# A change to a kernel

A Trainium2 kernel in Tile. Each change is traced through the code before it is run; then its result is given, and at the end why.

## The inputs

From the reference program:

~~~python
D_MODEL = 1024
BATCH = 1
SEQ = 256
DEPTH = 2
GRID_W = 64
CTX_LEN = 256
N_MIXERS = 2
N_A_LAYERS = (DEPTH + 1) // 2
N_B_LAYERS = DEPTH // 2
N_DENSE_LAYERS = (DEPTH + 1) // 2
N_MOE_LAYERS = DEPTH // 2
EPS = 1e-6
NEG_BIG = -1e30
HG_HEADS = 8
HG_DK = 128
HG_DV = D_MODEL // HG_HEADS
HG_FDIM = HG_HEADS * HG_DK
HG_IN_DIM = 3 * HG_FDIM + 2 * D_MODEL
HG_CHUNK = 32
SW_HEADS = 16
SW_KV_HEADS = 4
SW_GROUP = SW_HEADS // SW_KV_HEADS
SW_HEAD_DIM = 64
SW_Q_DIM = SW_HEADS * SW_HEAD_DIM
SW_KV_DIM = SW_KV_HEADS * SW_HEAD_DIM
SW_WINDOW = 128
SW_BLOCK = 128
ROPE_THETA = 10000.0
D_FF = 2816
N_EXPERTS = 8
TOP_K = 2
D_EXPERT = 3584
kernel_name = 'hybrid_hgrn2_swa_moe_diffusion_trunk'
_drawn_inputs = setup_inputs
def setup_inputs(seed: int = 0) -> dict:
    key = jax.random.key(seed)
    ks = jax.random.split(key, 20)
    d = D_MODEL
    nrm = lambda k, shape, s: jax.random.normal(k, shape, jnp.float32) * s
    return {
        'x': nrm(ks[0], (BATCH, SEQ, d), 1.0),
        'c': nrm(ks[1], (BATCH, d), 1.0),
        'ctx': nrm(ks[2], (BATCH, CTX_LEN, d), 1.0),
        'c_ctx': nrm(ks[3], (d,), 1.0),
        'w_mod': nrm(ks[4], (DEPTH, d, 6 * d), 0.5 * d ** -0.5),
        'b_mod': nrm(ks[5], (DEPTH, 6 * d), 0.01),
        'hg_w_in': nrm(ks[6], (N_A_LAYERS, d, HG_IN_DIM), d ** -0.5),
        'hg_lb_logits': nrm(ks[7], (N_A_LAYERS, 2, HG_FDIM), 1.0),
        'hg_norm_w': 1.0 + nrm(ks[8], (N_A_LAYERS, HG_DV), 0.1),
        'hg_w_out': nrm(ks[9], (N_A_LAYERS, d, d), d ** -0.5),
        'sw_w_qkv': nrm(ks[10], (N_B_LAYERS, d, SW_Q_DIM + 2 * SW_KV_DIM), d ** -0.5),
        'sw_q_norm': 1.0 + nrm(ks[11], (N_B_LAYERS, SW_HEAD_DIM), 0.1),
        'sw_k_norm': 1.0 + nrm(ks[12], (N_B_LAYERS, SW_HEAD_DIM), 0.1),
        'sw_sink': nrm(ks[13], (N_B_LAYERS, SW_HEADS), 1.0),
        'sw_w_out': nrm(ks[14], (N_B_LAYERS, SW_Q_DIM, d), SW_Q_DIM ** -0.5),
        'ff_w_gate_up': nrm(ks[15], (N_DENSE_LAYERS, d, 2 * D_FF), d ** -0.5),
        'ff_w_down': nrm(ks[16], (N_DENSE_LAYERS, D_FF, d), D_FF ** -0.5),
        'moe_router': nrm(ks[17], (N_MOE_LAYERS, d, N_EXPERTS), d ** -0.5),
        'moe_w_gate_up': nrm(ks[18], (N_MOE_LAYERS, N_EXPERTS, d, 2 * D_EXPERT), d ** -0.5),
        'moe_w_down': nrm(ks[19], (N_MOE_LAYERS, N_EXPERTS, D_EXPERT, d), D_EXPERT ** -0.5),
    }
def setup_inputs(seed=0):
    import zlib
    import numpy as np
    out = dict(_drawn_inputs(seed))
    spreads = {}
    factors = {'sw_q_norm': 8.0, 'sw_k_norm': 8.0, 'sw_sink': 8.0}
    for name, (base, spread) in spreads.items():
        noise = np.random.default_rng([zlib.crc32(name.encode()), seed]).standard_normal(out[name].shape)
        drawn = base * np.exp(spread * noise) if base else spread * noise
        out[name] = jnp.asarray(drawn.astype(out[name].dtype))
    for name, factor in factors.items():
        out[name] = (out[name] * factor).astype(out[name].dtype)
    return out
~~~

## The kernel

This version passes the check below. Parts that the changes do not touch are left out, as marked.

~~~python
from contextlib import ExitStack
import numpy as np
import concourse.bass as bass
import concourse.tile as tile
from concourse import mybir
F32 = mybir.dt.float32
F32R = mybir.dt.float32r
I32 = mybir.dt.int32
U32 = mybir.dt.uint32
AF = mybir.ActivationFunctionType
ALU = mybir.AluOpType
AX = mybir.AxisListType
PSUM = bass.MemoryType.PSUM
P = 128
D = 1024
KB = D // P
NT = 512
NCTX = 256
EPS = 1e-6
HEADS = 8
LEVELS = (1, 2, 4, 8, 16, 32, 64)
FB = 22
SW_H = 16
NE = 8
DE = 3584
EB = DE // P
EC = DE // 512
BIG = 3.0e38
HALF = (slice(0, NCTX), slice(NCTX, NT))
PE_MOD1 = (10, 11)
DVE_MOD1 = tuple(c for c in range(24) if c // 2 not in PE_MOD1)
def view(ap, off, dims):
    return bass.AP(tensor=ap.tensor, offset=ap.offset + off, ap=[list(ap.ap[0])] + [list(d) for d in dims])
class Trunk:
    def __init__(self, tc, ctx, ins, out):
        self.tc, self.nc, self.ins, self.out, self.ctx = tc, tc.nc, ins, out, ctx
        self.const = ctx.enter_context(tc.tile_pool(name="const", bufs=1))
        self.stream = ctx.enter_context(tc.tile_pool(name="stream", bufs=2))
        self.psum = ctx.enter_context(ExitStack())
        self.resident = ctx.enter_context(ExitStack())
        self.xp, self.hp, self.work = (self.pool(self.resident, n, "right") for n in ("xp", "hp", "work"))
        self.slots = {"raw": [(self.stream, 4)], "whi": [(self.stream, 2)], "wlo": [(self.stream, 2)]}
        self.turn = {"raw": 0, "whi": 0, "wlo": 0}
    def pool(self, es, name, side=None):
        return es.enter_context(self.tc.tile_pool(name=name, bufs=1, side=side, reuse_waits="tile"))
    def banks(self, **tags):
        self.psum.close()
        self.ps = self.psum.enter_context(self.tc.tile_pool(name="ps", bufs=1, space=PSUM, reuse_waits="tile"))
        self.tags = tags
    def bank(self, tag):
        return self.ps.tile([P, NT], F32, name="ps_" + tag, tag=tag, bufs=self.tags[tag])
    def more(self, pool, **bufs):
        for tag, n in bufs.items():
            self.slots[tag].append((pool, n))
            self.turn[tag] = 0
    def slot(self, tag, dtype):
        at = self.turn[tag]
        self.turn[tag] = (at + 1) % sum(n for _, n in self.slots[tag])
        for pool, n in self.slots[tag]:
            if at < n:
                return pool.tile([P, 2048], dtype, name=tag, tag=tag, bufs=n)
            at -= n
    def fewer(self):
        for tag in self.slots:
            self.slots[tag] = self.slots[tag][:1]
            self.turn[tag] = 0
    def raw(self, src, n):
        t = self.slot("raw", F32)
        self.nc.sync.dma_start(t[:, :n], src)
        return t[:, :n]
    def split_into(self, hi, lo, x):
        self.nc.scalar.activation(hi, x, AF.Copy)
        self.nc.vector.tensor_tensor(lo, x, hi.bitcast(F32), op=ALU.subtract)
    def weights(self, src, n, pool=None):
        r = self.raw(src, n)
        if pool:
            hi, lo = (pool.tile([P, 2048], F32R, name=t, tag=t, bufs=2) for t in ("ohi", "olo"))
        else:
            hi, lo = self.slot("whi", F32R), self.slot("wlo", F32R)
        self.split_into(hi[:, :n], lo[:, :n], r)
        return hi[:, :n], lo[:, :n]
    def mm3(self, out, l, r, first, last):
        mm = self.nc.tensor.matmul
        mm(out, l[0], r[0], start=first, stop=False)
        mm(out, l[0], r[1], start=False, stop=False)
        mm(out, l[1], r[0], start=False, stop=last)
    def setup(self):
        nc = self.nc
        c = self.const
        self.ident = c.tile([P, P], F32, name="ident")
        nc.sync.dma_start(self.ident, self.ins["ident"])
        ct = c.tile([P, KB, 2], F32, name="ct")
        nc.sync.dma_start(ct, self.ins["cT"])
        self.x = self.xp.tile([P, KB, NT], F32, name="x")
        for d in range(0, KB, 4):
            nc.sync.dma_start(self.x[:, d:d + 4], self.ins["xT"][:, d:d + 4])
        self.bmod = c.tile([P, 2, 48], F32, name="bmod")
        nc.sync.dma_start(self.bmod, self.ins["bmod"])
        self.ones = c.tile([P, P], F32, name="ones")
        nc.vector.memset(self.ones, 1.0)
        self.cs = c.tile([P, KB, 32], F32, name="cs")
        nc.vector.memset(self.cs, 0.0)
        sg = c.tile([P, KB, 2], F32, name="sg")
        nc.scalar.activation(sg, ct, AF.Sigmoid)
        nc.vector.tensor_tensor(self.cs[:, :, 0:2], ct, sg, op=ALU.mult)
        self.warm = c.tile([P, 2], F32, name="warm")
        nc.vector.memset(self.warm, EPS)
        self.sqacc, self.rstd = [None, None], [None, None]
        self.h = [self.hp.tile([P, KB, NT], F32R, name=n) for n in ("hhi", "hlo")]
        self.mod = [c.tile([P, 48, 2], F32, name=f"mod{i}") for i in range(2)]
    def modulation(self, layer, cc, tag="a"):
        nc = self.nc
        part = self.bank(tag)
        for kh in range(2):
            w = self.raw(self.ins["wmod0"][cc, kh] if layer == 0 else self.ins["wmod1"][PE_MOD1.index(cc), kh], 2048).rearrange("p (k n) -> p k n", k=4)
            for j in range(4):
                nc.tensor.matmul(part[32 * j:32 * j + 32, :], self.cs[:, kh * 4 + j, :], w[:, j, :],
                                 start=(kh == 0), stop=(kh == 1), tile_position=(0, 32 * j))
        psb = self.work.tile([P, NT], F32, name="psb", tag="psb", bufs=2)
        nc.scalar.copy(psb, part)
        def finish():
            tr = self.bank(tag)
            for f in range(4):
                nc.tensor.transpose(tr[:, f * P:(f + 1) * P], psb[:, f * P:(f + 1) * P], self.ident)
            m = self.mod[layer][:, cc * 4:cc * 4 + 4, :]
            nc.vector.tensor_reduce(m, tr.rearrange("p (f j m) -> p f m j", f=4, j=4)[:, :, 0:2, :], axis=AX.X, op=ALU.add)
            self.modbias(layer, cc * 4, 4)
        return finish
    def modbias(self, layer, f, n):
        m = self.mod[layer][:, f:f + n, :]
        b = self.bmod[:, layer, f:f + n].unsqueeze(2).to_broadcast([P, n, 2])
        self.nc.vector.tensor_tensor(m, m, b, op=ALU.add)
        if f // 8 in (1, 4):
            self.nc.vector.tensor_scalar(m, m, 1.0, None, op0=ALU.add)
    def modulation1(self, n):
        nc = self.nc
        c = DVE_MOD1[n]
        w = self.raw(self.ins["wmod1t"][n], 2048).rearrange("p (b k) -> p b k", b=2)
        for b in range(2):
            for who in range(2):
                nc.vector.scalar_tensor_tensor(self.junk, w[:, b], 1.0, self.crow[:, who], op0=ALU.mult, op1=ALU.mult,
                                               accum_out=self.mod[1][:, 2 * c + b, who:who + 1])
        self.modbias(1, 2 * c, 2)
    def mcol(self, layer, part, d, who):
        return self.mod[layer][:, part * 8 + d, who:who + 1]
    def squares(self, d, s, first=0, last=KB - 1):
        nc = self.nc
        sq = self.norm_tile()
        if d == last:
            nc.scalar.activation(self.warm[:, 1:2], self.warm[:, 0:1], AF.Abs_reciprocal_sqrt)
        nc.scalar.activation(sq, self.x[:, d, HALF[s]], AF.Square)
        if d == first:
            self.sqacc[s] = sq
        else:
            nc.vector.tensor_tensor(self.sqacc[s], self.sqacc[s], sq, op=ALU.add)
    def normalizer(self, s):
        ssq = self.bank("c")[:, :256]
        self.nc.tensor.matmul(ssq, self.ones, self.sqacc[s], start=True, stop=True)
        self.rstd[s], ms, tmp = (self.norm_tile() for _ in range(3))
        self.rsqrt(self.rstd[s], ssq, 1.0 / D, ms, tmp)
    def norm_tile(self):
        return self.work.tile([P, 256], F32, name="norm", tag="norm", bufs=8)
    def rsqrt(self, out, x, scale, ms, tmp):
        nc = self.nc
        nc.scalar.activation(out, x, AF.Abs_reciprocal_sqrt, scale=scale, bias=self.warm[:, 0:1])
        nc.vector.tensor_scalar(ms, x, scale, EPS, op0=ALU.mult, op1=ALU.add)
        nc.vector.tensor_tensor(tmp, out, out, op=ALU.mult)
        nc.vector.scalar_tensor_tensor(tmp, tmp, -0.5, ms, op0=ALU.mult, op1=ALU.mult)
        nc.vector.scalar_tensor_tensor(out, tmp, 1.5, out, op0=ALU.add, op1=ALU.mult)
    def modulated(self, layer, part, s, emit=None, blocks=range(KB)):
        nc = self.nc
        hi, lo = self.h
# ... lines 173 to 182 left out
    def residual(self, layer, part, d, y, s):
        x = self.x[:, d, HALF[s]]
        self.nc.vector.scalar_tensor_tensor(x, y, self.mcol(layer, part, d, 1 - s), x, op0=ALU.mult, op1=ALU.add)
    def hgrn2(self):
        nc, ins = self.nc, self.ins
        with ExitStack() as es:
# ... lines 189 to 202 left out
            masks = hw.tile([P, 5, 32], mybir.dt.uint8, name="masks")
            nc.vector.tensor_copy(masks, self.raw(ins["masks"], 160).rearrange("p (l t) -> p l t", l=5))
            normw = hw.tile([P, P], F32, name="normw")
            nc.sync.dma_start(normw, ins["normw"])
            lg = hw.tile([P, 2, HEADS], F32, name="lg")
            nc.sync.dma_start(lg, ins["lb"])
            ex = hw.tile([P, 2, HEADS], F32, name="lex")
            lb = hw.tile([P, 2, HEADS], F32, name="lbd")
            om = hw.tile([P, 2, HEADS], F32, name="lom")
# ... lines 212 to 217 left out
            V, G = [None] * 4, [None] * 4
            def tok_major(src, c):
                acc = [self.bank("a") for _ in range(2)]
                w = [t.rearrange("p (k n) -> p k n", k=KB) for t in self.weights(src[c], 2048)]
                for i in range(4):
                    for k in range(KB):
                        self.mm3(acc[i // 2][:, i % 2 * 256:i % 2 * 256 + 256], [t[:, k, i * P:(i + 1) * P] for t in h],
                                 [t[:, k, :] for t in w], k == 0, k == KB - 1)
                return acc
            def begin():
                va = [self.bank(t) for t in "aabb"]
                V[0] = hw.tile([P, 4, 256], F32, name="V", tag="V", bufs=2)
# ... lines 230 to 247 left out
            def values(c):
                V[c] = hw.tile([P, 4, 256], F32, name="V", tag="V", bufs=2)
                for i, a in enumerate(tok_major(ins["wv"], c)):
                    nc.scalar.copy(V[c][:, 2 * i:2 * i + 2].rearrange("p a b -> p (a b)"), a)
            def out_gate(c):
                G[c] = hw.tile([P, 4, 256], F32, name="G", tag="G", bufs=4)
                for i, a in enumerate(tok_major(ins["wg"], c)):
                    sg = hw.tile([P, NT], F32, name="gsg", tag="sig", bufs=4)
                    nc.scalar.activation(sg, a, AF.Sigmoid)
                    nc.vector.tensor_tensor(sg, a, sg, op=ALU.mult)
                    nc.gpsimd.tensor_tensor(G[c][:, 2 * i:2 * i + 2].rearrange("p a (h v) -> p (a h) v", h=2),
                                            sg.rearrange("p (h v) -> p h v", h=4),
                                            normw.unsqueeze(1).to_broadcast([P, 4, P]), op=ALU.mult)
            def project(hd, khs=(0, 1), acc=None):
                acc = acc or [self.bank("a") for _ in range(3)]
                for kh in khs:
                    w = [t.rearrange("p (k n) -> p k n", k=4) for t in self.weights(ins["whead"][hd, kh], 1536)]
                    for k in range(4):
                        kk = kh * 4 + k
                        for j in range(3):
                            self.mm3(acc[j], [t[:, k, j * P:(j + 1) * P] for t in w], [t[:, kk, :] for t in h], kk == 0, kk == KB - 1)
                return acc
            def gates(hd, acc):
                q = hw.tile([P, NT], F32, name="q", tag="q", bufs=2)
                F = hw.tile([P, 2, NT], F32, name="F", tag="F", bufs=1)
                K = hw.tile([P, 2, NT], F32, name="K", tag="K", bufs=2)
                Q = hw.tile([P, 2, NT], F32, name="Q", tag="Q", bufs=2)
                sg = hw.tile([P, NT], F32, name="qsg", tag="sig", bufs=4)
                nc.scalar.activation(sg, acc[0], AF.Sigmoid)
                nc.vector.tensor_tensor(q, acc[0], sg, op=ALU.mult)
                for dr in range(2):
                    z = acc[1 + dr]
                    nc.scalar.activation(F[:, 1 - dr], z, AF.Sigmoid)
                    kg = hw.tile([P, NT], F32, name="ksg", tag="sig", bufs=4)
# ... lines 282 to 287 left out
                kk = hw.tile([P, NT], F32, name="kk", tag="sig", bufs=4)
                nc.gpsimd.tensor_tensor(kk, K[:, 0], K[:, 1], op=ALU.add)
                return q, kk, F, K, Q
            def levels(hd, q, kk, T, K, Q):
                S = hw.tile([P, 4, P], F32, name="S", tag="S", bufs=2)
                near = hw.tile([P, 4, 32], F32, name="near", tag="near", bufs=2)
                def blocks(keys, queries, m):
                    sp = self.bank("b")
                    for i in range(4):
                        for j in range(P // m):
                            nc.tensor.matmul(sp[m * j:m * j + m, i * m:(i + 1) * m], keys[:, i * P + m * j:i * P + m * j + m], queries(i, j),
                                             start=True, stop=True, tile_position=(0, m * j))
                    return sp[:, :4 * m].rearrange("p (i t) -> p i t", i=4)
                nc.scalar.copy(near, blocks(kk, lambda i, j: q[:, i * P + 32 * j:i * P + 32 * j + 32], 32))
                A, O = K[:, 0], K[:, 1]
                for li, b in enumerate(LEVELS):
# ... lines 304 to 310 left out
                    T2 = hw.tile([P, 2, L // 2], F32, name=f"T{2 * b}", tag=f"T{2 * b}", bufs=1)
                    nc.vector.tensor_tensor(T2, view(T, 0, [[L, 2], [2, nb]]), view(T, 1, [[L, 2], [2, nb]]), op=ALU.mult)
                    A2 = hw.tile([P, NT], F32, name="A", tag="A", bufs=2)
# ... lines 314 to 333 left out
                    A, T = A2, T2
                return S, T, (A, O)
            def states(hd, K, T):
                cols = slice(hd % 2 * P, hd % 2 * P + P)
                st = hw.tile([P, 2, 3, P], F32, name="st", tag="st", bufs=2)
                before = [{}, {}]
                for dr, order in ((0, (0, 1, 2, 3)), (1, (1, 0, 3, 2))):
# ... lines 341 to 344 left out
                    kt = hw.tile([P, 3 * P], F32, name="kt", tag="kt", bufs=1)
# ... lines 346 to 358 left out
            def readout(hd, S, Q, before):
# ... lines 360 to 370 left out
                ss = hw.tile([P, 4, 4], F32, name="ss", tag="ss", bufs=2)
                sq = hw.tile([P, NT], F32, name="osq", tag="sig", bufs=4)
# ... lines 373 to 379 left out
            def turn(hd):
                tp = self.bank("b")
                for i in range(4):
                    nc.tensor.transpose(tp[:, i * P:(i + 1) * P], G[hd // 2][:, i, hd % 2 * P:hd % 2 * P + P], self.ident)
                self.split_into(h[0][:, hd], h[1][:, hd], tp)
# ... lines 385 to 387 left out
            for hd in range(HEADS):
                S, T, K = levels(hd, *g)
                Q = g[4]
# ... lines 391 to 396 left out
                if hd in (1, 3, 6):
                    values(hd // 2 + 1 if hd < 6 else 3)
                if hd == HEADS - 1:
                    for i in range(HEADS - 2):
                        turn(i)
                before = states(hd, K, T)
                for f in done:
                    f()
                done = [self.modulation(0, 4 + hd)] if hd < 6 else []
                late.append((hd, S, Q, before))
                if hd != HEADS - 2:
# ... lines 408 to 411 left out
                turn(i)
    def outproj(self, src, layer, halves, ahead, at):
        with ExitStack() as es:
            ow = self.pool(es, "ow")
            w = [[t.rearrange("p (k n) -> p k n", k=KB) for t in self.weights(src[c], 2048, ow if c > 1 else None)] for c in range(4)]
            y = {}
            def take(d, s, ks):
                if ks[0] == 0:
                    y[d, s] = self.bank("a")[:, :256]
                for k in ks:
                    self.mm3(y[d, s], [t[:, k, d % 2 * P:d % 2 * P + P] for t in w[d // 2]], [t[:, k, at[s]] for t in self.h], k == 0, k == KB - 1)
                if ks[-1] == KB - 1:
                    self.residual(layer, 2, d, y[d, s], s)
                    self.squares(d, s)
            for d, s in ahead:
                take(d, s, range(KB - 2))
            for s in halves:
                for d in range(KB):
                    take(d, s, range(KB - 2, KB) if (d, s) in ahead else range(KB))
                yield s
    def dense(self):
        nc, ins = self.nc, self.ins
        with ExitStack() as es:
            self.banks(a=7, c=1)
            h = self.h
            for s in self.outproj(ins["hgout"], 0, (0, 1), [(d, 0) for d in range(4)] + [(0, 1)], HALF):
                if s == 0:
                    late = [self.modulation(0, cc) for cc in (10, 11)]
# ... lines 440 to 445 left out
            self.crow = fw.tile([P, 2, D], F32, name="crow")
            self.junk = fw.tile([P, D], F32, name="junk")
# ... lines 448 to 451 left out
            def products(gu, w, cols):
                for j in range(2):
                    for k in range(KB):
                        self.mm3(gu[j][:, cols], [t[:, k, j * P:(j + 1) * P] for t in w], [t[:, k, cols] for t in h], k == 0, k == KB - 1)
            def act(gu):
                sg = fw.tile([P, NT], F32, name="sg", tag="sg", bufs=2)
                nc.scalar.activation(sg, gu[0], AF.Silu)
                nc.vector.tensor_tensor(sg, gu[1], sg, op=ALU.mult)
                hi, lo = (fw.tile([P, NT], F32R, name=n, tag=n, bufs=12) for n in ("ahi", "alo"))
                self.split_into(hi, lo, sg)
                return hi, lo
            def chunk(f):
                return [t.rearrange("p (k n) -> p k n", k=KB) for t in self.weights(ins["ffgu"][f], 2048)]
            def down(g, acts):
                for c in range(4):
                    w = [t.rearrange("p (k n) -> p k n", k=KB) for t in self.weights(ins["ffd"][g, c], 2048)]
                    for j in range(2):
                        d = 2 * c + j
                        y = self.bank("a")
                        for k in range(KB):
                            self.mm3(y, [t[:, k, j * P:(j + 1) * P] for t in w], acts[k], k == 0, k == KB - 1)
                        for s in range(2):
                            self.residual(0, 5, d, y[:, HALF[s]], s)
            def last_down(acts):
                nb = len(acts)
                w = {}
                def take(c, s, first, last):
                    for j in range(2):
                        d = 2 * c + j
                        y = self.bank("a")[:, :256]
                        for k in range(nb):
                            self.mm3(y, [t[:, j * P:(j + 1) * P] for t in w[c][k]], [t[:, HALF[s]] for t in acts[k]], k == 0, k == nb - 1)
                        self.residual(0, 5, d, y, s)
                        self.squares(d, s, first, last)
                for c in range(4):
                    if c < 2:
                        r = self.raw(ins["ffd"][2, c][:, :nb * 256], nb * 256)
                        w[c] = []
                        for q in range(nb // 2):
                            hi, lo = (fw.tile([P, NT], F32R, name=n, tag=n, bufs=12) for n in ("ahi", "alo"))
# ... lines 492 to 525 left out
    def keys(self, s):
        for b in range(2):
            for k in range(KB):
                self.mm3(self.ka[b][:, HALF[s]], [t[:, k, b * P:(b + 1) * P] for t in self.kv[0]], [t[:, k, HALF[s]] for t in self.h], k == 0, k == KB - 1)
    def values(self, s):
        va = self.bank("a")
        for i in range(2):
            for k in range(KB):
                self.mm3(va[:, i * 256:(i + 1) * 256], [t[:, k, (2 * s + i) * P:(2 * s + i + 1) * P] for t in self.h],
                         [t[:, k, :] for t in self.kv[1]], k == 0, k == KB - 1)
        return va
    def attention(self):
        nc, ins = self.nc, self.ins
        with ExitStack() as es, ExitStack() as es_qk:
            h = self.h
            aw = self.pool(es, "aw")
            qk = self.pool(es_qk, "qk")
            cst = aw.tile([P, 4, 256], F32, name="cst")
            nc.sync.dma_start(cst, ins["attc"])
            cos, sin = cst[:, 0], cst[:, 1]
            perm, bd = cst[:, 2, :P], cst[:, 2, P:]
            cap = [cst[:, 3, :P], cst[:, 3, P:]]
            vec = aw.tile([P, 20], F32, name="vec")
            nc.sync.dma_start(vec, ins["attv"])
            qnw, knw, sink = vec[:, 0:1], vec[:, 1:2], vec[:, 4:20]
            nsink = aw.tile([P, 16], F32, name="nsink")
            nc.vector.tensor_scalar(nsink, sink, -1.0, None, op0=ALU.mult)
            def normed(ps, out, w, lat):
                n = NT
                raw = qk.tile([P, NT], F32, name="qkraw", tag="qkraw", bufs=2)
                sq = qk.tile([P, NT], F32, name="qksq", tag="qksq", bufs=2)
                for i, p in enumerate(ps):
                    m = n // len(ps)
                    nc.scalar.copy(raw[:, i * m:(i + 1) * m], p)
                    nc.scalar.activation(sq[:, i * m:(i + 1) * m], p, AF.Square)
                ss = self.bank("c")
                nc.tensor.matmul(ss, bd, sq, start=True, stop=True)
                rs = qk.tile([P, NT], F32, name="qkrs", tag="qkrs", bufs=2)
                ms = qk.tile([P, NT], F32, name="qkms", tag="qkms", bufs=2)
                self.rsqrt(rs, ss, 1.0 / 64, ms, sq)
                nc.vector.scalar_tensor_tensor(out, raw, w, rs, op0=ALU.mult, op1=ALU.mult)
                rot = self.bank("c")
                lo = lat[0]
                nc.tensor.matmul(rot[:, :n - lo], perm, out[:, lo:], start=True, stop=True)
                r = (n - lo) // 256
                c3, s3 = (t.unsqueeze(1).to_broadcast([P, r, 256]) for t in (cos, sin))
                o3 = out[:, lo:].rearrange("p (r n) -> p r n", r=r)
                t3 = sq[:, :n - lo].rearrange("p (r n) -> p r n", r=r)
                nc.vector.tensor_tensor(t3, rot[:, :n - lo].rearrange("p (r n) -> p r n", r=r), s3, op=ALU.mult)
                nc.gpsimd.tensor_tensor(o3, o3, c3, op=ALU.mult)
                nc.vector.tensor_tensor(o3, o3, t3, op=ALU.add)
            K = aw.tile([P, 2, NT], F32, name="K")
            V = aw.tile([P, 4, 256], F32, name="V")
            Q = aw.tile([P, KB, 256], F32, name="Q")
            self.keys(1)
            for b in range(2):
                normed([self.ka[b]], K[:, b], knw, (NCTX, NT))
            self.va.append(self.values(1))
            for s in range(2):
                nc.scalar.copy(V[:, 2 * s:2 * s + 2].rearrange("p a b -> p (a b)"), self.va[s])
            self.banks(a=4, t=2, c=2)
            def queries(c):
                w = [t.rearrange("p (k n) -> p k n", k=KB) for t in self.weights(ins["swq"][c], 2048)]
                acc = self.bank("a")
                for b in range(2):
                    for k in range(KB):
                        self.mm3(acc[:, b * 256:(b + 1) * 256], [t[:, k, b * P:(b + 1) * P] for t in w], [t[:, k, HALF[1]] for t in h], k == 0, k == KB - 1)
                normed([acc], Q[:, 2 * c:2 * c + 2].rearrange("p a b -> p (a b)"), qnw, (0, NT))
            def scores(j, i):
                out = []
                for half in range(2):
                    rows = slice(64 * half, 64 * half + 64)
                    hc = 2 * j + half
                    s = self.bank("a")
                    nc.tensor.matmul(s, Q[rows, j, i * P:(i + 1) * P], K[rows, j // 4, :], start=True, stop=True)
                    part = slice(NT - P, NT) if i == 0 else slice(NCTX, NCTX + P)
                    nc.vector.tensor_tensor(s[:, part], s[:, part], cap[i], op=ALU.min)
                    st = aw.tile([P, 8], F32, name="st", tag="st", bufs=6)
                    mx, nm, sm, es, rd = (st[:, q:q + 1] for q in range(5))
                    nc.vector.reduce_max(mx, s, axis=AX.X)
                    nc.vector.tensor_scalar(nm, mx, -0.125, nsink[:, hc:hc + 1], op0=ALU.mult, op1=ALU.min)
                    p = aw.tile([P, NT], F32, name="p", tag="p", bufs=5)
                    nc.scalar.activation(p, s, AF.Exp, bias=nm, scale=0.125, accum_out=sm)
                    nc.scalar.activation(es, sink[:, hc:hc + 1], AF.Exp, bias=nm)
                    nc.vector.tensor_tensor(rd, sm, es, op=ALU.add)
                    nc.vector.reciprocal(rd, rd)
                    nc.vector.tensor_scalar(p, p, rd, None, op0=ALU.mult)
                    out.append(p)
                return out
            def turned(ps):
                out = []
                for half, p in enumerate(ps):
                    tp = self.bank("t")
                    for t in range(4):
                        nc.tensor.transpose(tp[:, t * P:(t + 1) * P], p[:, t * P:(t + 1) * P], self.ident)
                    pt = aw.tile([P, NT], F32, name="pt", tag="pt", bufs=4)
                    nc.scalar.copy(pt, tp)
                    out.append(pt)
                return out
            ob = [None]
            def mix(j, i, pts):
                if i == 0:
                    ob[0] = self.bank("c")
                for t in range(4):
                    for half in range(2):
                        kv = 2 * (j // 4) + half
                        nc.tensor.matmul(ob[0][64 * half:64 * half + 64, i * P:(i + 1) * P], V[:, t, kv * 64:(kv + 1) * 64],
                                         pts[half][:, t * P:(t + 1) * P], start=(t == 0), stop=(t == 3), tile_position=(0, 64 * half))
                if i == 1:
                    self.split_into(h[0][:, j, HALF[0]], h[1][:, j, HALF[0]], ob[0][:, :256])
            units = [(j, i) for j in range(KB) for i in range(2)]
            soft, turn = {}, {}
            queries(0)
            for n in range(len(units) + 2):
                if n % 4 == 0 and n < 12:
                    queries(n // 4 + 1)
                if n in (2, 6):
                    self.modulation(1, PE_MOD1[n // 4], "t")()
                if n == 12:
                    es_qk.close()
                if n < len(units):
                    soft[n] = scores(*units[n])
                if 0 < n <= len(units):
                    turn[n - 1] = turned(soft.pop(n - 1))
                if n > 1:
                    mix(*units[n - 2], turn.pop(n - 2))
            for s in self.outproj(ins["swout"], 1, (1,), [(d, 1) for d in range(3)], (None, HALF[0])):
                pass
    def experts(self):
        nc, tc, ins = self.nc, self.tc, self.ins
        with ExitStack() as es:
            self.banks(a=5, b=2, c=1)
            ew = self.pool(es, "ew")
            cst = ew.tile([P, 3, P], F32, name="moec")
            nc.sync.dma_start(cst, ins["moec"])
            tri, iota, lt = cst[:, 0], cst[:, 1], cst[:, 2, :64].rearrange("p (a b) -> p a b", a=8)
            rt = ew.tile([P, KB, NE], F32, name="rt")
            nc.sync.dma_start(rt, ins["router"])
            th = ew.tile([P, 2, D], F32R, name="th")
            tl = ew.tile([P, 2, D], F32R, name="tl")
            acc = ew.tile([P, 2, D], F32, name="acc")
            lg = [self.bank("b"), self.bank("b")]
            def emit(d, t):
                tp = self.bank("a")
                for i in range(2):
                    nc.tensor.matmul(lg[i][:, :NE], t[:, i * P:(i + 1) * P], rt[:, d], start=(d == 0), stop=(d == KB - 1))
                    nc.tensor.transpose(tp[:, i * P:(i + 1) * P], t[:, i * P:(i + 1) * P], self.ident)
                cols = slice(d * P, (d + 1) * P)
                h2 = tp[:, :256].rearrange("p (i n) -> p i n", i=2)
                nc.scalar.activation(th[:, :, cols], h2, AF.Copy)
                nc.vector.tensor_tensor(tl[:, :, cols], h2, th[:, :, cols].bitcast(F32), op=ALU.subtract)
# ... lines 677 to 683 left out
            gf = ew.tile([P, D], F32, name="gf")
            for c in range(2):
                dg = self.work.tile([P, NT], F32, name="dg", tag="psb", bufs=2)
# ... lines 687 to 691 left out
            logit = ew.tile([P, 2, NE], F32, name="logit")
# ... lines 693 to 696 left out
            cmp = ew.tile(sh, F32, name="cmp")
            eq = ew.tile(sh, F32, name="eq")
            rank = ew.tile([P, 2, NE], F32, name="rank")
# ... lines 700 to 704 left out
            sel = ew.tile([P, 3, 2, NE], F32, name="sel")
# ... lines 706 to 708 left out
            top = ew.tile([P, 4, 2], F32, name="top")
            pick = ew.tile([P, 2, NE], F32, name="pick")
# ... lines 711 to 713 left out
            mx = ew.tile([P, 2], F32, name="mx")
# ... lines 715 to 720 left out
            gate = ew.tile([P, 2, NE], F32, name="gate")
            for r in range(2):
                nc.vector.tensor_tensor(top[:, r], top[:, r], top[:, 2], op=ALU.mult)
                nc.vector.tensor_tensor(sel[:, r], sel[:, r], top[:, r].unsqueeze(2).to_broadcast([P, 2, NE]), op=ALU.mult)
            nc.vector.tensor_tensor(gate, sel[:, 0], sel[:, 1], op=ALU.add)
            pp = self.bank("c")
            nc.tensor.matmul(pp[:, 0:NE], tri, sel[:, 2, 0], start=True, stop=True)
            nc.tensor.matmul(pp[:, NE:2 * NE], self.ones, sel[:, 2, 0], start=True, stop=False)
            nc.tensor.matmul(pp[:, NE:2 * NE], tri, sel[:, 2, 1], start=False, stop=True)
            nc.tensor.matmul(pp[:, 2 * NE:3 * NE], self.ones, sel[:, 2, 0], start=True, stop=False)
            nc.tensor.matmul(pp[:, 2 * NE:3 * NE], self.ones, sel[:, 2, 1], start=False, stop=True)
            slot = ew.tile([P, 2, 2, NE], F32, name="slot")
            nc.vector.tensor_scalar(slot[:, 1], sel[:, 2], -1000.0, 1000.0, op0=ALU.mult, op1=ALU.add)
            nc.vector.tensor_tensor(slot[:, 0], slot[:, 1], pp[:, :2 * NE].rearrange("p (i e) -> p i e", i=2), op=ALU.add)
            nc.vector.tensor_scalar(slot[:, 1], slot[:, 0], -float(P), None, op0=ALU.add)
            most = ew.tile([P, 2], F32, name="most")
            nc.vector.reduce_max(most[:, 0:1], pp[:, 2 * NE:3 * NE], axis=AX.X)
            mosti = ew.tile([P, 1], I32, name="mosti")
            nc.vector.tensor_copy(mosti, most[:, 0:1])
            self.resident.close()
            self.more(self.pool(es, "ahead", "right"), raw=5, whi=1, wlo=1)
            def gather(e, over):
                hot = ew.tile([P, 2, P], F32R, name="hot", tag="hot", bufs=2)
                for i in range(2):
                    nc.vector.tensor_scalar(hot[:, i], iota, slot[:, over, i, e:e + 1], None, op0=ALU.is_equal)
                xe = [ew.tile([P, KB, P], F32R, name="xe" + n, tag="xe" + n, bufs=2) for n in "hl"]
                for n, src in enumerate((th, tl)):
                    for c in range(2):
                        g = self.bank("a")
                        for k in range(4):
                            d = 4 * c + k
                            for i in range(2):
                                nc.tensor.matmul(g[:, k * P:(k + 1) * P], src[:, i, d * P:(d + 1) * P], hot[:, i], start=(i == 0), stop=(i == 1))
                        nc.scalar.activation(xe[n][:, 4 * c:4 * c + 4].rearrange("p k n -> p (k n)"), g, AF.Copy)
                tp = self.bank("c")
                for i in range(2):
                    nc.tensor.transpose(tp[:, i * P:(i + 1) * P], hot[:, i].bitcast(F32), self.ident)
                hotT = ew.tile([P, 2 * P], F32R, name="hotT", tag="hotT", bufs=2)
                nc.scalar.activation(hotT, tp[:, :2 * P], AF.Copy)
                return xe, hotT
            def up(e, c, xe):
                gu = [self.bank("a") for _ in range(2)]
                for j in range(2):
                    for kh in range(2):
                        w = [t.rearrange("p (k n) -> p k n", k=4) for t in self.weights(ins["moegu"][e, c, j, kh], 2048)]
                        for k in range(4):
                            kk = kh * 4 + k
                            self.mm3(gu[j], [t[:, kk] for t in xe], [t[:, k, :] for t in w], kk == 0, kk == KB - 1)
                sg = ew.tile([P, NT], F32, name="esg", tag="esg", bufs=2)
                nc.scalar.activation(sg, gu[0], AF.Silu)
                nc.vector.tensor_tensor(sg, gu[1], sg, op=ALU.mult)
                t = self.bank("c")
                for k in range(4):
                    nc.tensor.transpose(t[:, k * P:(k + 1) * P], sg[:, k * P:(k + 1) * P], self.ident)
                hi = ew.tile([P, NT], F32R, name="eahi", tag="eahi", bufs=2)
                lo = ew.tile([P, NT], F32R, name="ealo", tag="ealo", bufs=2)
                self.split_into(hi, lo, t)
                return hi, lo
            def down(e, c, act, y):
                for q in range(2):
                    w = [t.rearrange("p (k n) -> p k n", k=2) for t in self.weights(ins["moed"][e, c, q], 2048)]
                    for k in range(2):
                        f = 2 * q + k
                        for n in range(2):
                            self.mm3(y[n], [t[:, f * P:(f + 1) * P] for t in act], [t[:, k, n * NT:(n + 1) * NT] for t in w],
                                     c == 0 and f == 0, c == EC - 1 and f == 3)
            def finished(y):
                out = []
                for n in range(2):
                    yg = ew.tile([P, NT], F32, name="yg", tag="yg", bufs=2)
                    nc.vector.tensor_tensor(yg, y[n], gf[:, n * NT:(n + 1) * NT], op=ALU.mult)
                    hi, lo = (ew.tile([P, NT], F32R, name=t, tag=t, bufs=2) for t in ("yhi", "ylo"))
                    self.split_into(hi, lo, yg)
                    out.append((hi, lo))
                return out
            def scatter(e, hotT, ys):
                for n, (hi, lo) in enumerate(ys):
                    cols = slice(n * NT, (n + 1) * NT)
                    for i in range(2):
                        o = self.bank("a")
                        nc.tensor.matmul(o, hotT[:, i * P:(i + 1) * P], hi, start=True, stop=False)
                        nc.tensor.matmul(o, hotT[:, i * P:(i + 1) * P], lo, start=False, stop=True)
                        nc.vector.scalar_tensor_tensor(acc[:, i, cols], o, gate[:, i, e:e + 1], acc[:, i, cols], op0=ALU.mult, op1=ALU.add)
            def run(over):
                work = [(e, c) for e in range(NE) for c in range(EC)]
# ... lines 806 to 831 left out
    def run(self):
        self.setup()
        self.hgrn2()
        self.dense()
        self.attention()
        self.experts()
def layout(inp):
# ... lines 839 to 876 left out
    vec[:, 0] = np.tile(f("sw_q_norm")[0], 2)
    vec[:, 1] = np.tile(f("sw_k_norm")[0], 2)
# ... lines 879 to 884 left out
    ang = np.tile(np.concatenate([row, row, col, col], 1), (1, 2)).T
# ... lines 886 to 888 left out
        first = r % 32 < 16
# ... lines 890 to 905 left out
def kernel(**inputs):
    import concourse.bacc as bacc
    from concourse.bass_utils import run_bass_kernel_spmd
    nc = bacc.Bacc("TRN2", target_bir_lowering=False, num_devices=1)
    arrays = layout(inputs)
    ins = {n: nc.dram_tensor(n, a.shape, mybir.dt.from_np(a.dtype), kind="ExternalInput").ap() for n, a in arrays.items()}
    out = nc.dram_tensor("out", (1, 256, D), F32, kind="ExternalOutput").ap()
    with tile.TileContext(nc) as tc, ExitStack() as ctx:
        Trunk(tc, ctx, ins, out).run()
    r = run_bass_kernel_spmd(nc, [arrays], core_ids=[0])
    return r.results[0]["out"]
~~~

## The check

Each version is built for the chip and then run in the instruction-level simulator with its race detector on. The run must end, and the outputs must be finite and agree with the reference within bounds. A version can fail by a data race, a semaphore race, a deadlock, NaN or inf, wrong values, a read of memory that it has not written, or a refusal by the build. The simulator fills memory that was never written with NaN and refuses most reads of bytes that still belong to an earlier tile. Tile gives a tile its slot at its first write; tiles of one tag take their slots in the order in which the code first writes them, while other ready work may be reordered; a deadlock over slots is found when the kernel is built.

## Change 1, to the kernel above

~~~diff
--- before.py
+++ after.py
@@ -412,10 +412,11 @@
                 turn(i)
     def outproj(self, src, layer, halves, ahead, at):
         with ExitStack() as es:
-            ow = self.pool(es, "ow")
-            w = [[t.rearrange("p (k n) -> p k n", k=KB) for t in self.weights(src[c], 2048, ow if c > 1 else None)] for c in range(4)]
-            y = {}
+            ow = self.pool(es, "ow") if len(halves) > 1 else None
+            w, y = {}, {}
             def take(d, s, ks):
+                if d // 2 not in w:
+                    w[d // 2] = [t.rearrange("p (k n) -> p k n", k=KB) for t in self.weights(src[d // 2], 2048, ow if d > 3 else None)]
                 if ks[0] == 0:
                     y[d, s] = self.bank("a")[:, :256]
                 for k in ks:
@@ -536,10 +537,10 @@
         return va
     def attention(self):
         nc, ins = self.nc, self.ins
-        with ExitStack() as es, ExitStack() as es_qk:
+        with ExitStack() as es:
             h = self.h
+            self.more(self.pool(self.ctx, "early"), raw=6)
             aw = self.pool(es, "aw")
-            qk = self.pool(es_qk, "qk")
             cst = aw.tile([P, 4, 256], F32, name="cst")
             nc.sync.dma_start(cst, ins["attc"])
             cos, sin = cst[:, 0], cst[:, 1]
@@ -550,36 +551,29 @@
             qnw, knw, sink = vec[:, 0:1], vec[:, 1:2], vec[:, 4:20]
             nsink = aw.tile([P, 16], F32, name="nsink")
             nc.vector.tensor_scalar(nsink, sink, -1.0, None, op0=ALU.mult)
-            def normed(ps, out, w, lat):
-                n = NT
-                raw = qk.tile([P, NT], F32, name="qkraw", tag="qkraw", bufs=2)
-                sq = qk.tile([P, NT], F32, name="qksq", tag="qksq", bufs=2)
-                for i, p in enumerate(ps):
-                    m = n // len(ps)
-                    nc.scalar.copy(raw[:, i * m:(i + 1) * m], p)
-                    nc.scalar.activation(sq[:, i * m:(i + 1) * m], p, AF.Square)
+            def normed(ps, out, w, first):
+                t = self.slot("raw", F32)
+                raw, sq, rs, ms = (t[:, i * NT:(i + 1) * NT] for i in range(4))
+                nc.scalar.activation(raw, ps, AF.Copy, scale=w)
+                nc.scalar.activation(sq, ps, AF.Square)
+                turned, rest = raw[:, first * 256:], 2 - first
+                rot = self.bank("c")[:, :rest * 256]
+                nc.tensor.matmul(rot, perm, turned, start=True, stop=True)
                 ss = self.bank("c")
                 nc.tensor.matmul(ss, bd, sq, start=True, stop=True)
-                rs = qk.tile([P, NT], F32, name="qkrs", tag="qkrs", bufs=2)
-                ms = qk.tile([P, NT], F32, name="qkms", tag="qkms", bufs=2)
                 self.rsqrt(rs, ss, 1.0 / 64, ms, sq)
-                nc.vector.scalar_tensor_tensor(out, raw, w, rs, op0=ALU.mult, op1=ALU.mult)
-                rot = self.bank("c")
-                lo = lat[0]
-                nc.tensor.matmul(rot[:, :n - lo], perm, out[:, lo:], start=True, stop=True)
-                r = (n - lo) // 256
-                c3, s3 = (t.unsqueeze(1).to_broadcast([P, r, 256]) for t in (cos, sin))
-                o3 = out[:, lo:].rearrange("p (r n) -> p r n", r=r)
-                t3 = sq[:, :n - lo].rearrange("p (r n) -> p r n", r=r)
-                nc.vector.tensor_tensor(t3, rot[:, :n - lo].rearrange("p (r n) -> p r n", r=r), s3, op=ALU.mult)
-                nc.gpsimd.tensor_tensor(o3, o3, c3, op=ALU.mult)
-                nc.vector.tensor_tensor(o3, o3, t3, op=ALU.add)
-            K = aw.tile([P, 2, NT], F32, name="K")
+                cos3, sin3 = (c.unsqueeze(1).to_broadcast([P, rest, 256]) for c in (cos, sin))
+                raw3, rot3, ms3 = (c.rearrange("p (r n) -> p r n", n=256) for c in (turned, rot, ms[:, :rest * 256]))
+                nc.gpsimd.tensor_tensor(raw3, raw3, cos3, op=ALU.mult)
+                nc.vector.tensor_tensor(ms3, rot3, sin3, op=ALU.mult)
+                nc.gpsimd.tensor_tensor(raw3, raw3, ms3, op=ALU.add)
+                nc.vector.tensor_tensor(out, *(c.rearrange("p (r n) -> p r n", n=256) for c in (raw, rs)), op=ALU.mult)
+            K = aw.tile([P, 2, 2, 256], F32, name="K")
             V = aw.tile([P, 4, 256], F32, name="V")
-            Q = aw.tile([P, KB, 256], F32, name="Q")
+            Q = self.x[:, :, HALF[0]]
             self.keys(1)
             for b in range(2):
-                normed([self.ka[b]], K[:, b], knw, (NCTX, NT))
+                normed(self.ka[b], K[:, b], knw, 1)
             self.va.append(self.values(1))
             for s in range(2):
                 nc.scalar.copy(V[:, 2 * s:2 * s + 2].rearrange("p a b -> p (a b)"), self.va[s])
@@ -590,14 +584,14 @@
                 for b in range(2):
                     for k in range(KB):
                         self.mm3(acc[:, b * 256:(b + 1) * 256], [t[:, k, b * P:(b + 1) * P] for t in w], [t[:, k, HALF[1]] for t in h], k == 0, k == KB - 1)
-                normed([acc], Q[:, 2 * c:2 * c + 2].rearrange("p a b -> p (a b)"), qnw, (0, NT))
+                normed(acc, Q[:, 2 * c:2 * c + 2], qnw, 0)
             def scores(j, i):
                 out = []
                 for half in range(2):
                     rows = slice(64 * half, 64 * half + 64)
                     hc = 2 * j + half
                     s = self.bank("a")
-                    nc.tensor.matmul(s, Q[rows, j, i * P:(i + 1) * P], K[rows, j // 4, :], start=True, stop=True)
+                    nc.tensor.matmul(s, Q[rows, j, i * P:(i + 1) * P], K[rows, j // 4].rearrange("p a b -> p (a b)"), start=True, stop=True)
                     part = slice(NT - P, NT) if i == 0 else slice(NCTX, NCTX + P)
                     nc.vector.tensor_tensor(s[:, part], s[:, part], cap[i], op=ALU.min)
                     st = aw.tile([P, 8], F32, name="st", tag="st", bufs=6)
@@ -641,8 +635,6 @@
                     queries(n // 4 + 1)
                 if n in (2, 6):
                     self.modulation(1, PE_MOD1[n // 4], "t")()
-                if n == 12:
-                    es_qk.close()
                 if n < len(units):
                     soft[n] = scores(*units[n])
                 if 0 < n <= len(units):
@@ -738,12 +730,13 @@
             mosti = ew.tile([P, 1], I32, name="mosti")
             nc.vector.tensor_copy(mosti, most[:, 0:1])
             self.resident.close()
-            self.more(self.pool(es, "ahead", "right"), raw=5, whi=1, wlo=1)
+            self.more(self.pool(es, "ahead", "right"), whi=1, wlo=1)
+            ex = self.pool(es, "ex")
             def gather(e, over):
-                hot = ew.tile([P, 2, P], F32R, name="hot", tag="hot", bufs=2)
+                hot = ex.tile([P, 2, P], F32R, name="hot", tag="hot", bufs=2)
                 for i in range(2):
                     nc.vector.tensor_scalar(hot[:, i], iota, slot[:, over, i, e:e + 1], None, op0=ALU.is_equal)
-                xe = [ew.tile([P, KB, P], F32R, name="xe" + n, tag="xe" + n, bufs=2) for n in "hl"]
+                xe = [ex.tile([P, KB, P], F32R, name="xe" + n, tag="xe" + n, bufs=2) for n in "hl"]
                 for n, src in enumerate((th, tl)):
                     for c in range(2):
                         g = self.bank("a")
@@ -755,7 +748,7 @@
                 tp = self.bank("c")
                 for i in range(2):
                     nc.tensor.transpose(tp[:, i * P:(i + 1) * P], hot[:, i].bitcast(F32), self.ident)
-                hotT = ew.tile([P, 2 * P], F32R, name="hotT", tag="hotT", bufs=2)
+                hotT = ex.tile([P, 2 * P], F32R, name="hotT", tag="hotT", bufs=2)
                 nc.scalar.activation(hotT, tp[:, :2 * P], AF.Copy)
                 return xe, hotT
             def up(e, c, xe):
@@ -766,14 +759,14 @@
                         for k in range(4):
                             kk = kh * 4 + k
                             self.mm3(gu[j], [t[:, kk] for t in xe], [t[:, k, :] for t in w], kk == 0, kk == KB - 1)
-                sg = ew.tile([P, NT], F32, name="esg", tag="esg", bufs=2)
+                sg = ex.tile([P, NT], F32, name="esg", tag="esg", bufs=2)
                 nc.scalar.activation(sg, gu[0], AF.Silu)
                 nc.vector.tensor_tensor(sg, gu[1], sg, op=ALU.mult)
                 t = self.bank("c")
                 for k in range(4):
                     nc.tensor.transpose(t[:, k * P:(k + 1) * P], sg[:, k * P:(k + 1) * P], self.ident)
-                hi = ew.tile([P, NT], F32R, name="eahi", tag="eahi", bufs=2)
-                lo = ew.tile([P, NT], F32R, name="ealo", tag="ealo", bufs=2)
+                hi = ex.tile([P, NT], F32R, name="eahi", tag="eahi", bufs=4)
+                lo = ex.tile([P, NT], F32R, name="ealo", tag="ealo", bufs=4)
                 self.split_into(hi, lo, t)
                 return hi, lo
             def down(e, c, act, y):
@@ -787,9 +780,9 @@
             def finished(y):
                 out = []
                 for n in range(2):
-                    yg = ew.tile([P, NT], F32, name="yg", tag="yg", bufs=2)
+                    yg = ex.tile([P, NT], F32, name="yg", tag="esg", bufs=2)
                     nc.vector.tensor_tensor(yg, y[n], gf[:, n * NT:(n + 1) * NT], op=ALU.mult)
-                    hi, lo = (ew.tile([P, NT], F32R, name=t, tag=t, bufs=2) for t in ("yhi", "ylo"))
+                    hi, lo = (ex.tile([P, NT], F32R, name=t, tag=t, bufs=4) for t in ("eahi", "ealo"))
                     self.split_into(hi, lo, yg)
                     out.append((hi, lo))
                 return out
~~~

### Trace

1. Hunks in the diff's order.
 - `outproj`: pool `ow` only when `len(halves) > 1`; weights load at first use inside `take`. Tags raw, whi, wlo, ohi, olo.
 - `attention` head: pool `qk` goes; a left pool `early` on `self.ctx` adds six raw slots.
 - `normed`: four 512-column slices of one raw slot replace qk tiles; `rot` is taken from bank c before `ss`; the reciprocal root is applied last.
 - `K` becomes [P, 2, 2, 256]; `Q` becomes the view `self.x[:, :, HALF[0]]`.
 - `queries` and `scores` follow the new shapes; the `es_qk.close()` at n == 12 goes.
 - `experts`: `ahead` loses its raw slots; a pool `ex` holds hot, xe, hotT, esg, eahi, ealo; yg shares esg, yhi/ylo share eahi/ealo with four buffers.

2. `outproj` from dense. `ahead` is d = 0..3 at s = 0, then (0, 1). The first takes load w[0] and w[1] through `slot`, filling two whi and two wlo. At s = 0, d = 4 loads w[2] and d = 6 loads w[3], both with `ow if d > 3`, into the two ohi/olo buffers. All four exist before `yield s` at s = 0. The load order is still 0, 1, 2, 3, so nothing moves past the modulation calls that follow the yield.

3. `outproj` from attention. `ow` is None. `ahead` d = 0, 1, 2 loads w[0], w[1]. In the main loop d = 3 still uses w[1]; d = 4 asks for a third whi buffer. Does it wait on something later? w[0]'s last reader is d = 1 with k = 6, 7, already traced; d = 6 replaces w[1], last read at d = 3. Banks: three partial sums are open among a = 4, d = 3 takes the fourth, d = 4 reuses the one freed by `residual` of d = 0. No cycle arises.

4. Arithmetic of `normed`. Old: out = raw·w·rs, rotated by perm, then cos and sin. New: raw·w is rotated before the multiplication by rs. The scale rs comes from `bd`, used with 1/64 for 64-wide heads, so it is the same over the rows of one head if bd is the head block; perm mixes pairs inside a head. The two forms then agree. `sq` squares the unscaled `ps`, as before. For K, `first` = 1, so columns 0..255 take only rs. `scale=w` is a [P, 1] operand, which the Trainium skill's ScalarE page allows as a per-partition pointer. The GpSimd operands `raw3`, `cos3`, `ms3` lie in SBUF; only VectorE reads `rot3`, so GpSimd touches no PSUM.

5. Is `Q` over x safe? HALF[0] of x is written by `nc.vector.tensor_tensor(out, ...)`. Later uses of x in attention are `residual` and `squares` with s = 1, thus HALF[1]. Earlier reads of HALF[0] come before in the code, and Tile orders the overwrite after them. `scores` reads `Q[rows, j, i * P:...]`, whose columns for j = 2c, 2c+1 were written by `queries(c)` beforehand. Shapes [P, 2, 256] match on both sides of the last multiply, and `K[rows, j // 4]` flattens to 512 contiguous columns.

6. Space in attention, bytes per partition. const: 512 + 64 + 384 + 512 + 1024 + 64 + 32 + 768 = 3360. stream: 32768 + 16384 + 16384 = 65536. early: 49152. xp, hp, work: 16384 + 32768 + 12288 = 61440. aw: 4096 + 96 + 64 + 4096 + 4096 + 192 + 10240 + 8192 = 31072. Total 210560 against about 208 KiB, so it fits on printed tiles.

7. Space in experts before `resident.close()`: 3360 + 65536 + 49152 + 61440 plus ew. ew is 1536 + 256 + 3·8192 + 4096 plus small tiles of about 1750, near 32200. The sum is about 211700, under about 212,800. Afterwards: 118048 + 32200 + ahead 16384 + ex 40960 = 207592. This closes as well. `early` sits below aw and ew and outlives both, so stack order holds.

8. Expert buffers. yg uses esg, whose two buffers turn over after the transposes in `up` and after the `split_into` in `finished`. eahi/ealo with four buffers hold acts and finished pairs. The consuming order is in `run`, which is partly left out; this is not decided here. On the printed code, each tile's readers are its own `down` or `scatter`.

9. Bank c in `normed`. The lines in order:
 `rot = self.bank("c")[:, :rest * 256]`, `nc.tensor.matmul(rot, perm, turned, ...)`, `ss = self.bank("c")`, `nc.tensor.matmul(ss, bd, sq, ...)`, `self.rsqrt(rs, ss, 1.0 / 64, ms, sq)`, later `nc.vector.tensor_tensor(ms3, rot3, sin3, ...)`.
 So rot and ss are live together: two c banks are required. Inside the unit loop `self.banks(a=4, t=2, c=2)` gives two. Does `ob` hold one there? `queries` runs at n = 0, 4, 8; at n = 4 the last mix was unit 1 (i = 1), whose `split_into` frees ob. Two are free, so these calls go through.

10. The K calls come earlier: `normed(self.ka[b], K[:, b], knw, 1)` for b = 0, 1 stands above `self.banks(a=4, t=2, c=2)`. The banks in force are dense's: `self.banks(a=7, c=1)` is the last printed call. Those counts already use all eight banks. Old code took ss, read it in `rsqrt`, then took rot, so one c bank sufficed.
 New, b = 0: rot takes the single c slot at its first write. The ss matmul needs that slot, so it waits for rot's release. rot's only reader is the multiply into `ms3`. That multiply overwrites `ms`, which `rsqrt` writes by `tensor_scalar(ms, x, ...)` with x = ss and reads afterwards. So the reader of rot waits on ss, and ss waits on that reader.

11. Can reordering break the cycle? Tiles of one tag are first written in code order, so ss cannot precede rot. The multiply cannot precede `rsqrt`, because both write ms and data order is kept. With c = 1 the cycle holds on every schedule, and is met at the first K call. Parts of dense and last_down are left out, so a further `banks` call there is not visible; it is not assumed.

12. Weighing: slot reuse, the rotation algebra, the x overlay and the space sums close on the printed lines. What stays open is the one c bank of the printed dense pool against two live c tiles in the K calls. The forecast is a slot cycle found by the build, uncertain only through the unseen lines of dense.

Verdict before the run: it deadlocks (chance of passing: 42 in 100).

### Result

The version deadlocked.

~~~text
DeadlockException: Deadlock detected!
Tile ps_c_7744 (needed by I-7745, InstMatmult from kernel.py::563) is waiting for a slot of tag 'c' of pool 'ps' (bufs=1); all of that tag's slots are held by ps_c_7742.
If the tiles on a line above must be live at the same time, raise bufs= for their tag or give some of them another tag.
  line 906, in kernel: with tile.TileContext(nc) as tc, ExitStack() as ctx:
~~~

## Trying a fix

Steps 9 to 11 found this fault. The message's ps_c_7742, which holds the only slot of tag 'c' (bufs=1), is `rot`; ps_c_7744, needed by I-7745, is `ss`. The repair must end one's use before the other's first write, since dense's seven a banks leave no spare bank.

~~~diff
--- before.py
+++ after.py
@@ -558,9 +558,9 @@
                 nc.scalar.activation(sq, ps, AF.Square)
                 turned, rest = raw[:, first * 256:], 2 - first
-                rot = self.bank("c")[:, :rest * 256]
-                nc.tensor.matmul(rot, perm, turned, start=True, stop=True)
                 ss = self.bank("c")
                 nc.tensor.matmul(ss, bd, sq, start=True, stop=True)
                 self.rsqrt(rs, ss, 1.0 / 64, ms, sq)
+                rot = self.bank("c")[:, :rest * 256]
+                nc.tensor.matmul(rot, perm, turned, start=True, stop=True)
                 cos3, sin3 = (c.unsqueeze(1).to_broadcast([P, rest, 256]) for c in (cos, sin))
                 raw3, rot3, ms3 = (c.rearrange("p (r n) -> p r n", n=256) for c in (turned, rot, ms[:, :rest * 256]))
~~~

`ss` now has its last reader inside `rsqrt`, which needs nothing from `rot`, so `rot` can take the slot. The multiply into `ms3` then frees it for the next call. `turned` is still read before the GpSimd multiply overwrites it, and no space total changes. The remaining risk is a fault hidden by the first: the shared eahi/ealo and esg tags in the partly left-out `run`, or the narrow space margins of steps 6 and 7. Passing is likely. Chance of passing: 80 in 100.

The patched version passed the check.

The patched version passed, so `ss` and `rot` can share the one c bank in turn; it was not run on a chip. The patch cures the fault. In the K calls it gives up any overlap of `rot` with the use of `ss`. The try's "must end one's use before the other's first write" is too strong: the code also shows tag a, where `rot` of the K calls could go, since `self.ka` and `self.va` need not fill its seven banks. The lines that make `self.ka` are left out.

## Why change 1 failed

The rule is the one that the check states: tiles of one tag are first written in code order. A tile that takes the only slot of its tag therefore must not need, for its own last reader, a tile of that tag written later. In the starting kernel the last read of `ss`, in `rsqrt`, stood before the first write of `rot`, so one bank was enough.

On a chip. The build stops while the instructions are being ordered, so no program exists and nothing reaches a chip.

The trace in hindsight. The forecast was right. Steps 9 to 11 decided it and hold: two c tiles live at once, the older pool still in force at the K calls, and the write to `ms` that ties the reader of `rot` behind `ss`.

The space totals recount to 210560 and, with step 7's estimate of 32200 for ew, to 207592, both under about 208 KiB.

Step 4 took what perm and bd do from `layout`, which is partly left out; step 8 left the consuming order to the partly unseen `run`; step 11 allowed for an unseen `banks` call. The message settles the last by printing `bufs=1`. The patched version moves only the two lines of `rot` and keeps the rest of the change. Its pass settles for the check that the rotation before the multiplication by `rs`, the x overlay, the weight loads, the shared expert tags and the space sums hold together.

To carry over. When a change moves one bank's first write ahead of another's in the same tag, find which `banks` call governs each caller, and check whether the first tile's last reader depends on the second tile.
